# A change to a kernel

A Trainium2 kernel in Tile for eight cores. Each change is traced through the code before it is run; then its result is given, and at the end why.

## The reference

~~~python
import math
import jax, jax.numpy as jnp
from jax import lax
import numpy as np
D_MODEL = 4096
BATCH = 1
SEQ = 256
DEPTH = 1
MEM_LEN = 256
MIX_WIDTH = D_MODEL
DIFF_WIDTH = MIX_WIDTH // 2
FOURIER_WIDTH = MIX_WIDTH // 4
MEM_WIDTH = MIX_WIDTH - DIFF_WIDTH - FOURIER_WIDTH
DIFF_HEAD_DIM = 128
DIFF_HEADS = DIFF_WIDTH // (2 * DIFF_HEAD_DIM)
DIFF_V_DIM = 2 * DIFF_HEAD_DIM
FOURIER_GROUPS = 4
FOURIER_GROUP_DIM = FOURIER_WIDTH // FOURIER_GROUPS
MEM_HEADS = 4
MEM_HEAD_DIM = MEM_WIDTH // MEM_HEADS
Q_BLOCK = 128
RMS_EPS = 1e-6
LAMBDA_STD = 0.1
SPLIT_WIDTHS = (DIFF_WIDTH, DIFF_WIDTH, DIFF_WIDTH, DIFF_WIDTH,
                FOURIER_WIDTH, FOURIER_WIDTH,
                MEM_WIDTH, MEM_WIDTH)
IN_COLS = 4 * DIFF_WIDTH + 2 * FOURIER_WIDTH + 2 * MEM_WIDTH
kernel_name = 'hybrid_diffattn_fnet_memxattn_encoder'
def rms_norm(x, g):
    xf = x.astype(jnp.float32)
    y = xf * lax.rsqrt(jnp.mean(xf * xf, axis=-1, keepdims=True) + RMS_EPS)
    return (y * g.astype(jnp.float32)).astype(x.dtype)
def alibi_slopes(n_heads):
    return jnp.asarray([2.0 ** (-8.0 * (h + 1) / n_heads) for h in range(n_heads)], dtype=jnp.float32)
def diff_attention(q, k, v, lam, slopes):
    B, S = q.shape[0], q.shape[1]
    nb = S // Q_BLOCK
    scale = DIFF_HEAD_DIM ** -0.5
    q_blocks = jnp.moveaxis(q.reshape(B, nb, Q_BLOCK, DIFF_HEADS, 2, DIFF_HEAD_DIM), 1, 0)
    starts = jnp.arange(nb, dtype=jnp.int32) * Q_BLOCK
    k_pos = jnp.arange(S, dtype=jnp.int32)
    def one_block(args):
        qb, start = args
        s = jnp.einsum('bqhcd,bkhcd->bhcqk', qb, k, preferred_element_type=jnp.float32) * scale
        q_pos = start + jnp.arange(Q_BLOCK, dtype=jnp.int32)
        dist = jnp.abs(q_pos[:, None] - k_pos[None, :]).astype(jnp.float32)
        s = s - slopes[None, :, None, None, None] * dist[None, None, None]
        p = jax.nn.softmax(s, axis=-1)
        w = p[:, :, 0] - lam * p[:, :, 1]
        return jnp.einsum('bhqk,bkhe->bqhe', w.astype(v.dtype), v)
    out = lax.map(one_block, (q_blocks, starts))
    return jnp.moveaxis(out, 0, 1).reshape(B, S, DIFF_HEADS, DIFF_V_DIM)
def hybrid_layer(x, mem, g_in, w_in, g_mem, w_mem_k, w_mem_v, lam_q1, lam_k1, lam_q2, lam_k2,
                 g_subln, w_fourier, w_out, layer_idx, slopes):
    B, S, _ = x.shape
    h = rms_norm(x, g_in)
    proj = h @ w_in
    offsets = [int(o) for o in np.cumsum(SPLIT_WIDTHS)[:-1]]
    q_d, k_d, v_d, z_d, u_f, z_f, q_m, z_m = jnp.split(proj, offsets, axis=-1)
    lam_init = 0.8 - 0.6 * math.exp(-0.3 * layer_idx)
    lam = (jnp.exp(jnp.sum(lam_q1.astype(jnp.float32) * lam_k1.astype(jnp.float32)))
           - jnp.exp(jnp.sum(lam_q2.astype(jnp.float32) * lam_k2.astype(jnp.float32))) + lam_init)
    q = q_d.reshape(B, S, DIFF_HEADS, 2, DIFF_HEAD_DIM)
    k = k_d.reshape(B, S, DIFF_HEADS, 2, DIFF_HEAD_DIM)
    v = v_d.reshape(B, S, DIFF_HEADS, DIFF_V_DIM)
    o_d = diff_attention(q, k, v, lam, slopes)
    o_d = rms_norm(o_d, g_subln) * (1.0 - lam_init)
    y_d = o_d.reshape(B, S, DIFF_WIDTH) * jax.nn.silu(z_d)
    u = u_f.reshape(B, S, FOURIER_GROUPS, FOURIER_GROUP_DIM).astype(jnp.float32)
    f = jnp.fft.fft2(u, axes=(1, 3), norm='ortho').real.astype(x.dtype).reshape(B, S, FOURIER_WIDTH)
    y_f = (f @ w_fourier) * jax.nn.silu(z_f)
    m = rms_norm(mem, g_mem)
    km = (m @ w_mem_k).reshape(B, MEM_LEN, MEM_HEADS, MEM_HEAD_DIM)
    vm = (m @ w_mem_v).reshape(B, MEM_LEN, MEM_HEADS, MEM_HEAD_DIM)
    qm = q_m.reshape(B, S, MEM_HEADS, MEM_HEAD_DIM)
    sm = jnp.einsum('bshd,bmhd->bhsm', qm, km, preferred_element_type=jnp.float32) * (MEM_HEAD_DIM ** -0.5)
    pm = jax.nn.softmax(sm, axis=-1)
    o_m = jnp.einsum('bhsm,bmhd->bshd', pm.astype(vm.dtype), vm).reshape(B, S, MEM_WIDTH)
    y_m = o_m * jax.nn.silu(z_m)
    y = jnp.concatenate([y_d, y_f, y_m], axis=-1)
    return x + y @ w_out
def setup_float32(seed: int = 0) -> dict:
    key = jax.random.key(0)
    ks = jax.random.split(key, 16)
    f32 = jnp.float32
    x = jax.random.normal(ks[0], (BATCH, SEQ, D_MODEL), f32)
    mem = jax.random.normal(ks[1], (BATCH, MEM_LEN, D_MODEL), f32)
    g_in = 1.0 + 0.02 * jax.random.normal(ks[2], (DEPTH, D_MODEL), f32)
    w_in = jax.random.normal(ks[3], (DEPTH, D_MODEL, IN_COLS), f32) * D_MODEL ** -0.5
    g_mem = 1.0 + 0.02 * jax.random.normal(ks[4], (DEPTH, D_MODEL), f32)
    w_mem_k = jax.random.normal(ks[5], (DEPTH, D_MODEL, MEM_WIDTH), f32) * D_MODEL ** -0.5
    w_mem_v = jax.random.normal(ks[6], (DEPTH, D_MODEL, MEM_WIDTH), f32) * D_MODEL ** -0.5
    lam_q1 = LAMBDA_STD * jax.random.normal(ks[7], (DEPTH, DIFF_HEAD_DIM), f32)
    lam_k1 = LAMBDA_STD * jax.random.normal(ks[8], (DEPTH, DIFF_HEAD_DIM), f32)
    lam_q2 = LAMBDA_STD * jax.random.normal(ks[9], (DEPTH, DIFF_HEAD_DIM), f32)
    lam_k2 = LAMBDA_STD * jax.random.normal(ks[10], (DEPTH, DIFF_HEAD_DIM), f32)
    g_subln = 1.0 + 0.02 * jax.random.normal(ks[11], (DEPTH, DIFF_V_DIM), f32)
    w_fourier = jax.random.normal(ks[12], (DEPTH, FOURIER_WIDTH, FOURIER_WIDTH), f32) * FOURIER_WIDTH ** -0.5
    w_out = jax.random.normal(ks[13], (DEPTH, MIX_WIDTH, D_MODEL), f32) * MIX_WIDTH ** -0.5
    g_final = 1.0 + 0.02 * jax.random.normal(ks[14], (D_MODEL,), f32)
    return {'x': x, 'mem': mem, 'g_in': g_in, 'w_in': w_in, 'g_mem': g_mem, 'w_mem_k': w_mem_k,
            'w_mem_v': w_mem_v, 'lam_q1': lam_q1, 'lam_k1': lam_k1, 'lam_q2': lam_q2, 'lam_k2': lam_k2,
            'g_subln': g_subln, 'w_fourier': w_fourier, 'w_out': w_out, 'g_final': g_final}
def reference_float32(x, mem, g_in, w_in, g_mem, w_mem_k, w_mem_v, lam_q1, lam_k1, lam_q2, lam_k2,
              g_subln, w_fourier, w_out, g_final):
    slopes = alibi_slopes(DIFF_HEADS)
    h = x
    for l in range(DEPTH):
        h = hybrid_layer(h, mem, g_in[l], w_in[l], g_mem[l], w_mem_k[l], w_mem_v[l],
                         lam_q1[l], lam_k1[l], lam_q2[l], lam_k2[l], g_subln[l],
                         w_fourier[l], w_out[l], l, slopes)
    return rms_norm(h, g_final)
_drawn_inputs = setup_float32
def setup_float32(seed=0):
    import zlib
    import numpy as np
    out = dict(_drawn_inputs(seed))
    spreads = {}
    factors = {'g_in': 4.2,
     'g_mem': 8.0,
     'lam_k1': 45.6,
     'lam_q2': 5.559,
     'lam_k2': 3.766,
     'g_subln': 30.589,
     'g_final': 7.747,
     'lam_q1': 3.979}
    for name, (base, spread) in spreads.items():
        noise = np.random.default_rng([zlib.crc32(name.encode()), seed]).standard_normal(out[name].shape)
        drawn = base * np.exp(spread * noise) if base else spread * noise
        out[name] = __import__('jax').numpy.asarray(drawn.astype(out[name].dtype))
    for name, factor in factors.items():
        out[name] = (out[name] * factor).astype(out[name].dtype)
    return out
def setup_inputs():
    return {k: jnp.asarray(v).astype(jnp.bfloat16) for k, v in setup_float32(0).items()}
def reference(**inputs):
    out = reference_float32(**{k: v.astype(jnp.float32) for k, v in inputs.items()})
    return jax.tree.map(lambda v: v.astype(jnp.bfloat16), out)
~~~

## The kernel

This version passes the check below. Lines that stand in the diff are not repeated here, as marked.

~~~python
import numpy as np
import concourse.bass as bass
import concourse.tile as tile
from concourse import mybir
from concourse.kernels.custom_comms.mesh import tile_mesh_allgather_device
F32 = mybir.dt.float32
BF = mybir.dt.bfloat16
AF = mybir.ActivationFunctionType
ALU = mybir.AluOpType
AX = mybir.AxisListType
GROUPS = [list(range(8))]
D = 4096
S = 256
EPS = 1e-6
# ... lines 15 to 20 stand in the diff
        "w_out": (None, None, SHARD8),
    }
def kernel(tc, ins, outs):
    import ml_dtypes
    nc = tc.nc
    bf = ml_dtypes.bfloat16
    x, mem = ins["x"][0], ins["mem"][0]
    w_in = ins["w_in"][0]
    out = outs[0][0]
    def const(arr, name):
# ... lines 31 to 40 stand in the diff
    c_dist = const(dist.reshape(2, 128, 256).transpose(1, 0, 2).astype(bf), "c_dist")
# ... lines 42 to 125 stand in the diff
                    in_=ins["w_out"][0][q * 2048 + i * 1024 : q * 2048 + (i + 1) * 1024, :].rearrange("(c p) n -> p c n", p=128),
                )
        ones_f = cst.tile([128, 128], F32, name="ones_f")
        nc.vector.memset(ones_f[:], 1.0)
        ones_b = cst.tile([128, 128], BF, name="ones_b")
        nc.vector.memset(ones_b[:], 1.0)
        epst = cst.tile([128, 1], F32, name="epst")
# ... lines 133 to 216 stand in the diff
        nc.vector.tensor_reduce(ls[:], lp[:], axis=AX.X, op=ALU.add)
        le = cst.tile([128, 2], F32, name="le")
        nc.scalar.activation(le[:], ls[:], AF.Exp)
        lam = cst.tile([128, 4], F32, name="lam")
        nc.vector.scalar_tensor_tensor(lam[:, 0:1], le[:, 0:1], 0.2, le[:, 1:2], ALU.add, ALU.subtract)
        nc.vector.tensor_scalar(lam[:, 2:3], lam[:, 0:1], -1.0, None, ALU.mult)
        nc.vector.tensor_tensor(lam[:, 1:2], lam[:, 0:1], lam[:, 2:3], ALU.max)
        nc.vector.tensor_scalar(lam[:, 1:2], lam[:, 1:2], 1.0, None, ALU.add)
        nc.vector.reciprocal(lam[:, 1:2], lam[:, 1:2])
        nc.vector.tensor_tensor(lam[:, 2:3], lam[:, 2:3], lam[:, 1:2], ALU.mult)
# ... lines 227 to 241 stand in the diff
            e = wk.tile([128, 2, 256], F32, name="e", tag="e")
            sm = wk.tile([128, 2], F32, name="sm", tag="sm")
            for c in range(2):
                nc.scalar.activation(e[:, c, :], sc[:, c, :], AF.Exp, bias=mx[:, c : c + 1], accum_out=sm[:, c : c + 1])
            nc.vector.reciprocal(sm[:], sm[:])
            nc.vector.tensor_tensor(sm[:], sm[:], lam[:, 1:3], ALU.mult)
# ... lines 248 to 256 stand in the diff
                mm(oT[:, eh, :], v_sb[:, kh, eh * 128 : eh * 128 + 128], w_T[:, kh, :], eh == 0 and kh == 0, kh == 1)
        sq = cst.tile([128, 2, 256], BF, name="sq")
        nc.scalar.activation(sq[:], oT[:], AF.Square)
# ... lines 260 to 352 stand in the diff
            sm = wk.tile([128, 1], F32, name="msm", tag="sm")
            nc.scalar.activation(e[:], sp[:], AF.Exp, bias=mx[:], accum_out=sm[:])
# ... lines 355 to 393 stand in the diff
            tot = wk.tile([128, 1], F32, name="tot", tag="tot")
# ... lines 395 to 401 stand in the diff
~~~

## The check

Each version is built for the chip and then run in the instruction-level simulator with its race detector on. The run must end, and the outputs must be finite and agree with the reference within bounds. A version can fail by a data race, a semaphore race, a deadlock, NaN or inf, wrong values, a read of memory that it has not written, or a refusal by the build. The simulator fills memory that was never written with NaN and refuses most reads of bytes that still belong to an earlier tile. Tile gives a tile its slot at its first write; tiles of one tag take their slots in the order in which the code first writes them, while other ready work may be reordered; a deadlock over slots is found when the kernel is built.

## Change 1, to the kernel above

~~~diff
--- before.py
+++ after.py
@@ -15,6 +15,9 @@
 SHARD8 = ("core_a", "core_b", "hbm")
 def input_shard_spec():
     return {
+        "mem": (None, None, SHARD8),
+        "g_mem": (None, SHARD8),
+        "g_final": (SHARD8,),
         "w_mem_k": (None, None, SHARD8),
         "w_mem_v": (None, None, SHARD8),
         "w_fourier": (None, None, SHARD8),
@@ -31,10 +34,7 @@
         return nc.inline_tensor(np.ascontiguousarray(arr), name=name)
     t = np.arange(256)
     ang = 2 * np.pi * np.outer(t, t) / 256.0
-    C, Sn = np.cos(ang) / 16.0, np.sin(ang) / 16.0
-    dfts = np.concatenate([C[:, :129], Sn[:, 1:128]], axis=1)
-    c_dfts = const(dfts.reshape(2, 128, 256).transpose(1, 0, 2).astype(bf), "c_dfts")
-    fd = np.stack([0.5 * C, -0.5 * Sn], 0).reshape(2, 2, 128, 256).transpose(2, 0, 1, 3)
+    fd = np.stack([np.cos(ang), -np.sin(ang)], 0).reshape(2, 2, 128, 256).transpose(2, 0, 1, 3) / 16.0
     c_fd = const(fd.astype(bf), "c_fd")
     c_ident = const(np.eye(128).astype(bf), "c_ident")
     dist = np.abs(t[:, None] - t[None, :]).astype(np.float32)
@@ -42,84 +42,99 @@
     c_mask = const((np.arange(128)[:, None] % 32 == np.arange(32)[None, :]).astype(np.float32), "c_mask")
     slopes = np.array([2.0 ** (-8.0 * (h + 1) / 8) for h in range(8)], np.float32)
     c_slope = const(np.repeat(-slopes[:, None], 128, axis=1), "c_slope")
-    pid_sp = nc.sync.partition_id()
-    pid_pool = nc.gpsimd.partition_id()
     with (
         tc.tile_pool(name="cst", bufs=1) as cst,
         tc.tile_pool(name="big", bufs=1) as big,
         tc.tile_pool(name="wk", bufs=2) as wk,
         tc.tile_pool(name="ps", bufs=1, space=bass.MemoryType.PSUM) as ps,
     ):
-        raw = [big.tile([128, 8, 256], BF, name=f"xraw{q}", tag=f"raw{q}") for q in range(4)]
-        def load_raw(dst, src, q, engs):
-            v = src.rearrange("(T t) c -> t T c", t=32)
-            for b in range(4):
-                engs[b].dma_start(
-                    out=dst[32 * b : 32 * b + 32, :, :],
-                    in_=v[:, :, q * 1024 + b * 256 : q * 1024 + b * 256 + 256],
-                )
+        xflat = big.tile([128, 8320], BF, name="xflat", tag="xm")
+        xraw = xflat[:, 0:8192].rearrange("p (q T c) -> p q T c", q=4, T=8)
+        xv = x.rearrange("(T t) c -> t T c", t=32)
+        def load_x(q, b, eng):
+            eng.dma_start(
+                out=xraw[32 * b : 32 * b + 32, q], in_=xv[:, :, q * 1024 + b * 256 : q * 1024 + b * 256 + 256]
+            )
+        SEG = {"uz": 8192, "q": 0, "k": 2048, "v": 4096, "qz": 10240, "zd": 6144}
+        ORDER = ("uz", "q", "k", "v")
+        w1 = [big.tile([128, 4, 8, 256], BF, name=f"w1_{q}", tag=f"w1_{q}") for q in range(4)]
+        wq = [big.tile([128, 2, 8, 256], BF, name=f"wq_{q}", tag=f"wq_{q}") for q in range(4)]
+        W = {}
+        for q in range(4):
+            for i, s in enumerate(ORDER):
+                W[s, q] = w1[q][:, i]
+            W["qz", q] = wq[q][:, 0]
+            W["zd", q] = wq[q][:, 1]
+        for b in (0, 1):
+            load_x(0, b, nc.sync)
+        pid_sp = nc.sync.partition_id()
+        def load_w(s, q, j0=0, j1=8):
+            nc.sync.dma_start(
+                out=W[s, q][:, j0:j1, :],
+                in_=w_in[q * 1024 : (q + 1) * 1024, bass.ds(pid_sp * 256 + SEG[s], 256)].rearrange(
+                    "(p jj) n -> p jj n", jj=8
+                )[:, j0:j1, :],
+            )
         g1 = cst.tile([128, 4, 8], BF, name="g1")
-        gm = cst.tile([128, 4, 8], BF, name="gm")
-        w1 = [big.tile([128, 8, 1024], BF, name=f"w1_{q}", tag=f"w1_{q}") for q in range(4)]
-        wz = [big.tile([128, 8, 512], BF, name=f"wz_{q}", tag=f"wz_{q}") for q in range(4)]
-        def wsrc(q, base, n):
-            return w_in[q * 1024 : (q + 1) * 1024, bass.ds(pid_sp * n + base, n)].rearrange(
-                "(p jj) n -> p jj n", jj=8
-            )
-        load_raw(raw[0], x, 0, [nc.sync, nc.sync, nc.scalar, nc.scalar])
-        nc.gpsimd.dma_start(out=g1[:], in_=ins["g_in"][0].rearrange("(q p jj) -> p q jj", q=4, jj=8), )
+        gm = cst.tile([128, 4], BF, name="gm")
+        mask = cst.tile([128, 32], F32, name="mask")
+        nc.gpsimd.dma_start(out=g1[:], in_=ins["g_in"][0].rearrange("(q p jj) -> p q jj", q=4, jj=8))
+        for b in (2, 3):
+            load_x(0, b, nc.scalar)
+        for b in range(4):
+            load_x(1, b, nc.scalar)
+        nc.scalar.preload_act_table_set("natural_log_exp_and_others")
+        for j in (0, 4):
+            for s in ORDER:
+                load_w(s, 0, j, j + 4)
+        for b in range(4):
+            load_x(2, b, nc.gpsimd)
+        mraw = cst.tile([128, 8, 128], BF, name="mraw")
+        mv = mem.rearrange("(T t) c -> t T c", t=32)
+        for b in range(4):
+            nc.gpsimd.dma_start(out=mraw[32 * b : 32 * b + 32], in_=mv[:, :, b * 128 : b * 128 + 128])
+        nc.gpsimd.dma_start(out=gm[:], in_=ins["g_mem"][0].rearrange("(p jj) -> p jj", jj=4))
+        nc.gpsimd.dma_start(out=mask[:], in_=c_mask[:])
+        for b in range(4):
+            load_x(3, b, nc.sync)
         for q in range(1, 4):
-            load_raw(raw[q], x, q, [nc.gpsimd] * 4)
-        mask = cst.tile([128, 32], F32, name="mask")
-        nc.scalar.dma_start(out=mask[:], in_=c_mask[:])
-        for q in range(4):
-            nc.sync.dma_start(out=w1[q][:, :, 0:128], in_=wsrc(q, 8192, 128))
-            nc.sync.dma_start(out=w1[q][:, :, 128:384], in_=wsrc(q, 4096, 256))
-            nc.sync.dma_start(out=w1[q][:, :, 384:640], in_=wsrc(q, 0, 256))
-            nc.sync.dma_start(out=w1[q][:, :, 640:896], in_=wsrc(q, 2048, 256))
-            nc.sync.dma_start(out=w1[q][:, :, 896:1024], in_=wsrc(q, 10240, 128))
-        nc.gpsimd.dma_start(out=gm[:], in_=ins["g_mem"][0].rearrange("(q p jj) -> p q jj", q=4, jj=8))
-        ident = cst.tile([128, 128], BF, name="ident")
-        nc.gpsimd.dma_start(out=ident[:], in_=c_ident[:])
+            for s in ORDER:
+                load_w(s, q)
         distt = cst.tile([128, 2, 256], BF, name="distt")
-        nc.gpsimd.dma_start(out=distt[:], in_=c_dist[:])
+        nc.sync.dma_start(out=distt[:], in_=c_dist[:])
         slope = cst.tile([128, 1], F32, name="slope")
-        nc.gpsimd.dma_start(out=slope[:], in_=c_slope[bass.ds(pid_pool, 1), :].rearrange("o p -> p o"))
+        nc.sync.dma_start(out=slope[:], in_=c_slope[bass.ds(pid_sp, 1), :].rearrange("o p -> p o"))
         lamv = cst.tile([128, 4, 128], BF, name="lamv")
         for i, k in enumerate(("lam_q1", "lam_k1", "lam_q2", "lam_k2")):
             nc.gpsimd.dma_start(out=lamv[:, i, :], in_=ins[k][0:1, :].broadcast_to([128, 128]))
+        ident = cst.tile([128, 128], BF, name="ident")
+        nc.gpsimd.dma_start(out=ident[:], in_=c_ident[:])
         gsub = cst.tile([128, 2], BF, name="gsub")
         nc.gpsimd.dma_start(out=gsub[:], in_=ins["g_subln"][0].rearrange("(e p) -> p e", p=128))
+        for q in range(4):
+            load_w("qz", q)
+        wkt = [big.tile([128, 8, 4, 128], BF, name=f"wkt{i}") for i in range(2)]
+        for i, k in enumerate(("w_mem_k", "w_mem_v")):
+            for r in (0, 4):
+                nc.sync.dma_start(
+                    out=wkt[i][:, r : r + 4],
+                    in_=ins[k][0].rearrange("(r p jj) n -> p r jj n", p=128, jj=4)[:, r : r + 4],
+                )
+            if i == 0:
+                fd_t = cst.tile([128, 2, 2, 256], BF, name="fd_t")
+                nc.sync.dma_start(out=fd_t[:], in_=c_fd[:])
+                wf = cst.tile([128, 4, 2, 128], BF, name="wf")
+                nc.sync.dma_start(out=wf[:], in_=ins["w_fourier"][0].rearrange("(g a p) n -> p g a n", g=4, a=2))
+        for q in range(4):
+            load_w("zd", q)
         gfin = cst.tile([128, 512], BF, name="gfin")
-        nc.gpsimd.dma_start(
-            out=gfin[:], in_=ins["g_final"].rearrange("(o n) -> o n", o=1)[:, bass.ds(pid_pool * 512, 512)].broadcast_to([128, 512])
+        nc.sync.dma_start(out=gfin[:], in_=ins["g_final"].rearrange("(o n) -> o n", o=1).broadcast_to([128, 512]))
+        xres = cst.tile([128, 2, 512], BF, name="xres")
+        nc.sync.dma_start(
+            out=xres[:], in_=x.rearrange("(h p) c -> p h c", p=128)[:, :, bass.ds(pid_sp * 512, 512)]
         )
-        xres = cst.tile([128, 2, 512], BF, name="xres")
-        nc.gpsimd.dma_start(
-            out=xres[:], in_=x.rearrange("(h p) c -> p h c", p=128)[:, :, bass.ds(pid_pool * 512, 512)]
-        )
-        dfts_t = cst.tile([128, 2, 256], BF, name="dfts_t")
-        nc.gpsimd.dma_start(out=dfts_t[:], in_=c_dfts[:])
-        fd_t = cst.tile([128, 2, 2, 256], BF, name="fd_t")
-        nc.gpsimd.dma_start(out=fd_t[:], in_=c_fd[:])
-        wf = cst.tile([128, 4, 2, 128], BF, name="wf")
-        nc.gpsimd.dma_start(out=wf[:], in_=ins["w_fourier"][0].rearrange("(g a p) n -> p g a n", g=4, a=2))
-        for q in range(4):
-            nc.sync.dma_start(out=wz[q][:, :, 0:256], in_=wsrc(q, 6144, 256))
-            nc.sync.dma_start(out=wz[q][:, :, 256:384], in_=wsrc(q, 9216, 128))
-            nc.sync.dma_start(out=wz[q][:, :, 384:512], in_=wsrc(q, 11264, 128))
-        mraw = [big.tile([128, 8, 256], BF, name=f"mraw{q}", tag=f"raw{q}") for q in range(4)]
-        for q in range(4):
-            load_raw(mraw[q], mem, q, [nc.sync] * 4)
-        wkv = [big.tile([128, 8, 256], BF, name=f"wkv{q}") for q in range(4)]
-        for q in range(4):
-            for i, k in enumerate(("w_mem_k", "w_mem_v")):
-                nc.sync.dma_start(
-                    out=wkv[q][:, :, i * 128 : i * 128 + 128],
-                    in_=ins[k][0][q * 1024 : (q + 1) * 1024, :].rearrange("(p jj) n -> p jj n", jj=8),
-                )
         wo = [big.tile([128, 16, 512], BF, name=f"wo{q}", tag=f"w1_{q}") for q in range(2)]
-        for q in range(2):
+        for q in (1, 0):
             for i in range(2):
                 nc.sync.dma_start(
                     out=wo[q][:, 8 * i : 8 * i + 8, :],
@@ -133,84 +148,85 @@
         nc.vector.memset(epst[:], EPS)
         g1f = cst.tile([128, 4, 8], F32, name="g1f")
         nc.vector.tensor_copy(g1f[:], g1[:])
-        def prep(rawt, gf, nm):
-            xTt = big.tile([128, 4, 8, 256], BF, name=f"{nm}T", tag=("xT" if nm == "x" else "w1_2"))
-            xT = [xTt[:, q] for q in range(4)]
-            part = cst.tile([128, 4, 8], F32, name=f"{nm}part")
-            for q in range(4):
-                for jj in range(8):
-                    tr = wk.tile([128, 256], BF, name="tr", tag="tr", bufs=4)
-                    nc.vector.transpose(
-                        tr[:].rearrange("p (T t) -> p T t", t=32),
-                        rawt[q][:].rearrange("p T (i jj) -> p T i jj", jj=8)[:, :, :, jj],
-                    )
-                    nc.scalar.activation(xT[q][:, jj, :], tr[:], AF.Copy, scale=gf[:, q, jj : jj + 1])
-            for q in range(4):
-                for T in range(8):
-                    junk = wk.tile([128, 256], BF, name="junk", tag="junk", bufs=1)
-                    nc.scalar.activation(junk[:], rawt[q][:, T, :], AF.Square, accum_out=part[:, q, T : T + 1])
-            return xT, part
+        def mm(o, l, r, first, last):
+            nc.tensor.matmul(o, l, r, start=first, stop=last, skip_group_check=True)
+        xT = big.tile([128, 4, 8, 256], BF, name="xT")
+        xpart = cst.tile([128, 4, 8], F32, name="xpart")
+        def prep_x(q):
+            for jj in range(8):
+                tr = wk.tile([128, 256], BF, name="tr", tag="tr", bufs=4)
+                nc.vector.transpose(
+                    tr[:].rearrange("p (T t) -> p T t", t=32),
+                    xraw[:, q].rearrange("p T (i jj) -> p T i jj", jj=8)[:, :, :, jj],
+                )
+                if q == 0:
+                    nc.scalar.activation(xT[:, q, jj, :], tr[:], AF.Copy, scale=g1f[:, q, jj : jj + 1])
+                else:
+                    nc.vector.tensor_scalar(xT[:, q, jj, :], tr[:], g1f[:, q, jj : jj + 1], None, ALU.mult)
+            for T in range(8):
+                junk = wk.tile([128, 256], BF, name="junk", tag="junk", bufs=1)
+                nc.scalar.activation(junk[:], xraw[:, q, T, :], AF.Square, accum_out=xpart[:, q, T : T + 1])
         def stats(part, nm):
             ps1 = cst.tile([128, 8], F32, name=f"{nm}ps1")
-            nc.vector.tensor_reduce(ps1[:], part[:].rearrange("p q T -> p T q"), axis=AX.X, op=ALU.add)
+            nc.vector.tensor_reduce(ps1[:], part, axis=AX.X, op=ALU.add)
             md = wk.tile([128, 8, 32], F32, name=f"{nm}md", tag="md", bufs=1)
             nc.vector.tensor_tensor(
                 md[:], ps1[:].unsqueeze(2).to_broadcast([128, 8, 32]), mask[:].unsqueeze(1).to_broadcast([128, 8, 32]), ALU.mult
             )
             mdf = md[:].rearrange("p T t -> p (T t)")
             pst = ps.tile([128, 260], F32, name=f"{nm}pst", tag="w", bufs=3)
-            nc.tensor.matmul(pst[:, 0:256], ones_f[:], mdf, start=True, stop=True, skip_group_check=True)
+            mm(pst[:, 0:256], ones_f[:], mdf, True, True)
             for h in range(2):
-                nc.tensor.matmul(
-                    pst[:, 256 + 2 * h : 257 + 2 * h], mdf[:, h * 128 : h * 128 + 128], ones_f[:, 0:1],
-                    start=False, stop=True, skip_group_check=True,
-                )
+                mm(pst[:, 256 + 2 * h : 257 + 2 * h], mdf[:, h * 128 : h * 128 + 128], ones_f[:, 0:1], False, True)
             R = cst.tile([128, 260], F32, name=f"{nm}R")
             nc.scalar.activation(R[:, 0:256], pst[:, 0:256], AF.Ln, scale=1.0 / D, bias=epst[:])
             nc.scalar.activation(R[:, 256:260:2], pst[:, 256:260:2], AF.Ln, scale=1.0 / D, bias=epst[:])
             nc.scalar.activation(R[:, 0:256], R[:, 0:256], AF.Exp, scale=-0.5)
             nc.scalar.activation(R[:, 256:260:2], R[:, 256:260:2], AF.Exp, scale=-0.5)
             return R
-        xT, xpart = prep(raw, g1f, "x")
-        R = stats(xpart, "x")
-        uv = [ps.tile([128, 384], F32, name=f"uv{h}", tag=f"A{h}") for h in range(2)]
-        qT = ps.tile([128, 2, 256], F32, name="qTp", tag="A2")
-        kT = ps.tile([128, 2, 256], F32, name="kTp", tag="A3")
-        qmT = ps.tile([128, 256], F32, name="qmTp", tag="A4")
-        def mm(o, l, r, first, last):
-            nc.tensor.matmul(o, l, r, start=first, stop=last, skip_group_check=True)
-        for q in range(4):
-            for jj in range(8):
+        acc = {s: ps.tile([128, 2, 256], F32, name=f"{s}p", tag=f"A{i}") for i, s in enumerate(ORDER)}
+        def proj(s, q, j0=0, j1=8):
+            for jj in range(j0, j1):
                 f, l = (q == 0 and jj == 0), (q == 3 and jj == 7)
-                xc = xT[q][:, jj, :]
-                w = w1[q][:, jj, :]
-                for h in range(2):
-                    mm(uv[h][:], xc[:, h * 128 : h * 128 + 128], w[:, 0:384], f, l)
+                xc = xT[:, q, jj, :]
+                w = W[s, q][:, jj, :]
                 for c in range(2):
-                    mm(qT[:, c, :], w[:, 384 + c * 128 : 512 + c * 128], xc, f and c == 0, l)
-                for c in range(2):
-                    mm(kT[:, c, :], w[:, 640 + c * 128 : 768 + c * 128], xc, f and c == 0, l)
-                mm(qmT[:], w[:, 896:1024], xc, f, l)
-        u_sb = cst.tile([128, 2, 128], BF, name="u_sb")
-        v_sb = cst.tile([128, 2, 256], BF, name="v_sb")
-        for h in range(2):
-            nc.scalar.activation(u_sb[:, h, :], uv[h][:, 0:128], AF.Copy, scale=R[:, 256 + 2 * h : 257 + 2 * h])
-            nc.scalar.activation(v_sb[:, h, :], uv[h][:, 128:384], AF.Copy, scale=R[:, 256 + 2 * h : 257 + 2 * h])
-        q_sb = cst.tile([128, 2, 256], BF, name="q_sb")
-        k_sb = cst.tile([128, 2, 256], BF, name="k_sb")
+                    if s == "v":
+                        mm(acc[s][:, c, :], xc[:, c * 128 : c * 128 + 128], w, f and c == 0, l)
+                    else:
+                        mm(acc[s][:, c, :], w[:, c * 128 : c * 128 + 128], xc, f and c == 0, l)
+        prep_x(0)
+        for j in (0, 4):
+            for s in ORDER:
+                proj(s, 0, j, j + 4)
+        prep_x(1)
+        for s in ORDER:
+            proj(s, 1)
+        prep_x(2)
+        prep_x(3)
+        gmf = cst.tile([128, 4], F32, name="gmf")
+        nc.vector.tensor_copy(gmf[:], gm[:])
+        msnd = cst.tile([128, 1040], BF, name="msnd")
+        for jj in range(4):
+            tr = wk.tile([128, 256], BF, name="tr", tag="tr", bufs=4)
+            nc.vector.transpose(
+                tr[:].rearrange("p (T t) -> p T t", t=32),
+                mraw[:].rearrange("p T (i jj) -> p T i jj", jj=4)[:, :, :, jj],
+            )
+            nc.vector.tensor_scalar(msnd[:, jj * 256 : jj * 256 + 256], tr[:], gmf[:, jj : jj + 1], None, ALU.mult)
+        for T in range(8):
+            junk = wk.tile([128, 256], BF, name="junk", tag="junk", bufs=1)
+            nc.scalar.activation(
+                junk[:, 0:128], mraw[:, T, :], AF.Square, accum_out=msnd[:, 1024 + 2 * T : 1026 + 2 * T].bitcast(F32)
+            )
+        mflat = big.tile([128, 8320], BF, name="mflat", tag="xm")
+        m_all = mflat[:].rearrange("p (r f) -> p r f", r=8)
+        tile_mesh_allgather_device(tc, m_all, msnd[:], "R p f -> S p R f", replica_groups=GROUPS)
+        for s in ORDER:
+            proj(s, 2)
+        R = stats(xpart[:].rearrange("p q T -> p T q"), "x")
         Rb = R[:, 0:256]
-        for c in range(2):
-            nc.vector.scalar_tensor_tensor(q_sb[:, c, :], qT[:, c, :], 128.0 ** -0.5, Rb, ALU.mult, ALU.mult)
-            nc.vector.tensor_tensor(k_sb[:, c, :], kT[:, c, :], Rb, ALU.mult)
-        qk_snd = cst.tile([128, 2, 256], BF, name="qk_snd")
-        nc.vector.scalar_tensor_tensor(qk_snd[:, 0, :], qmT[:], 1.0 / 16.0, Rb, ALU.mult, ALU.mult)
-        vtp = ps.tile([128, 256], F32, name="vtp", tag="w", bufs=3)
-        for h in range(2):
-            mm(vtp[:], u_sb[:, h, :], dfts_t[:, h, :], h == 0, h == 1)
-        vt = cst.tile([128, 256], BF, name="vt")
-        nc.scalar.copy(vt[:], vtp[:])
-        vt_all = cst.tile([128, 8, 256], BF, name="vt_all")
-        tile_mesh_allgather_device(tc, vt_all[:], vt[:], "R p f -> S p R f", replica_groups=GROUPS)
+        Rb2 = Rb.unsqueeze(1).to_broadcast([128, 2, 256])
         lp = wk.tile([128, 2, 128], F32, name="lp", tag="e")
         nc.vector.tensor_tensor(lp[:], lamv[:, 0::2, :], lamv[:, 1::2, :], ALU.mult)
         ls = cst.tile([128, 2], F32, name="ls")
@@ -227,15 +243,46 @@
         nc.vector.scalar_tensor_tensor(lam[:, 3:4], lam[:, 1:2], EPS, lam[:, 1:2], ALU.mult, ALU.mult)
         gs = cst.tile([128, 2], F32, name="gs")
         nc.vector.tensor_scalar(gs[:], gsub[:], 0.8 * 0.5, None, ALU.mult)
-        wTp = [ps.tile([128, 2, 128], BF, name=f"wTp{h}", tag="w", bufs=3) for h in range(2)]
-        w_T = cst.tile([128, 2, 256], BF, name="w_T")
+        proj("uz", 3)
+        uz_snd = cst.tile([128, 2, 256], BF, name="uz_snd")
+        nc.vector.tensor_tensor(uz_snd[:], acc["uz"][:], Rb2, ALU.mult)
+        t2 = big.tile([128, 2, 16, 256], BF, name="t2", tag="w1_2")
+        t3 = big.tile([128, 2, 16, 256], BF, name="t3", tag="w1_3")
+        uz_all, qz_all = t2[:, 0], t3[:, 0]
+        yfm_all = t2[:, 1].rearrange("p (r e) t -> p r (e t)", r=8)
+        yd_all = t3[:, 1].rearrange("p (r e) t -> p r (e t)", r=8)
+        tile_mesh_allgather_device(
+            tc, uz_all.rearrange("p (r e) t -> p r (e t)", r=8), uz_snd[:].rearrange("p e t -> p (e t)"),
+            "R p f -> S p R f", replica_groups=GROUPS,
+        )
+        proj("q", 3)
+        q_sb = cst.tile([128, 2, 256], BF, name="q_sb")
+        nc.vector.scalar_tensor_tensor(q_sb[:], acc["q"][:], 128.0 ** -0.5, Rb2, ALU.mult, ALU.mult)
+        proj("k", 3)
+        kt = wk.tile([128, 2, 256], F32, name="kt", tag="sc")
+        nc.vector.tensor_tensor(kt[:], acc["k"][:], Rb2, ALU.mult)
+        k_hi = cst.tile([128, 2, 256], BF, name="k_hi")
+        k_lo = cst.tile([128, 2, 256], BF, name="k_lo")
+        nc.scalar.copy(k_hi[:], kt[:])
+        nc.vector.tensor_tensor(k_lo[:], kt[:], k_hi[:], ALU.subtract)
+        proj("v", 3)
+        v_sb = cst.tile([128, 2, 256], BF, name="v_sb")
+        for h in range(2):
+            nc.scalar.activation(v_sb[:, h, :], acc["v"][:, h, :], AF.Copy, scale=R[:, 256 + 2 * h : 257 + 2 * h])
+        acc["qz"] = ps.tile([128, 2, 256], F32, name="qzp", tag="A4")
+        sps = []
         for h in range(2):
             sp = ps.tile([128, 2, 256], F32, name="sp", tag="w", bufs=3)
             for c in range(2):
-                mm(sp[:, c, :], q_sb[:, c, h * 128 : h * 128 + 128], k_sb[:, c, :], c == 0, True)
+                mm(sp[:, c, :], q_sb[:, c, h * 128 : h * 128 + 128], k_hi[:, c, :], c == 0, False)
+                mm(sp[:, c, :], q_sb[:, c, h * 128 : h * 128 + 128], k_lo[:, c, :], False, True)
+            sps.append(sp)
+        proj("qz", 0)
+        wbs = []
+        for h in range(2):
             sc = wk.tile([128, 2, 256], F32, name="sc", tag="sc")
             nc.vector.scalar_tensor_tensor(
-                sc[:], distt[:, h, :].unsqueeze(1).to_broadcast([128, 2, 256]), slope[:], sp[:], ALU.mult, ALU.add
+                sc[:], distt[:, h, :].unsqueeze(1).to_broadcast([128, 2, 256]), slope[:], sps[h][:], ALU.mult, ALU.add
             )
             mx = wk.tile([128, 2], F32, name="mx", tag="mx")
             nc.vector.tensor_reduce(mx[:], sc[:], axis=AX.X, op=ALU.max, negate=True)
@@ -248,9 +295,30 @@
             nc.vector.tensor_scalar(e[:, 1, :], e[:, 1, :], sm[:, 1:2], None, ALU.mult)
             wb = wk.tile([128, 256], BF, name="wb", tag="wb")
             nc.vector.scalar_tensor_tensor(wb[:], e[:, 0, :], sm[:, 0:1], e[:, 1, :], ALU.mult, ALU.add)
+            wbs.append(wb)
+        for q in range(1, 4):
+            proj("qz", q)
+        qz_snd = cst.tile([128, 2, 256], BF, name="qz_snd")
+        nc.vector.scalar_tensor_tensor(qz_snd[:], acc["qz"][:], 1.0 / 16.0, Rb2, ALU.mult, ALU.mult)
+        tile_mesh_allgather_device(
+            tc, qz_all.rearrange("p (r e) t -> p r (e t)", r=8), qz_snd[:].rearrange("p e t -> p (e t)"),
+            "R p f -> S p R f", replica_groups=GROUPS,
+        )
+        w_T = cst.tile([128, 2, 256], BF, name="w_T")
+        for h in range(2):
+            wTp = ps.tile([128, 2, 128], BF, name="wTp", tag="w", bufs=3)
             for kh in range(2):
-                nc.tensor.transpose(wTp[h][:, kh, :], wb[:, kh * 128 : kh * 128 + 128], ident[:])
-            nc.scalar.copy(w_T[:, :, h * 128 : h * 128 + 128], wTp[h][:])
+                nc.tensor.transpose(wTp[:, kh, :], wbs[h][:, kh * 128 : kh * 128 + 128], ident[:])
+            nc.scalar.copy(w_T[:, :, h * 128 : h * 128 + 128], wTp[:])
+        Rm = stats(m_all[:, :, 1024:1040].bitcast(F32).rearrange("p r T -> p T r"), "m")
+        kmT = ps.tile([128, 256], F32, name="kmT", tag="A0")
+        for r in range(8):
+            for jj in range(4):
+                mm(kmT[:], wkt[0][:, r, jj, :], m_all[:, r, jj * 256 : jj * 256 + 256], r + jj == 0, r == 7 and jj == 3)
+        km_snd = cst.tile([128, 256], BF, name="km_snd")
+        nc.vector.tensor_tensor(km_snd[:], kmT[:], Rm[:, 0:256], ALU.mult)
+        km_all = big.tile([128, 8, 256], BF, name="km_all")
+        tile_mesh_allgather_device(tc, km_all[:], km_snd[:], "R p f -> S p R f", replica_groups=GROUPS)
         oT = ps.tile([128, 2, 256], F32, name="oT", tag="w", bufs=3)
         for eh in range(2):
             for kh in range(2):
@@ -260,93 +328,55 @@
         og = cst.tile([128, 2, 256], F32, name="og")
         for eh in range(2):
             nc.vector.tensor_scalar(og[:, eh, :], oT[:, eh, :], gs[:, eh : eh + 1], None, ALU.mult)
+        PQ = cst.tile([128, 4, 2, 2, 128], BF, name="PQ")
+        for wh in range(2):
+            for r in range(2):
+                pp = ps.tile([128, 4, 128], F32, name="pp", tag="w", bufs=3)
+                for a in range(2):
+                    mm(pp[:], fd_t[:, wh, a, r * 128 : r * 128 + 128], wf[:, :, a, :], a == 0, a == 1)
+                nc.scalar.copy(PQ[:, :, r, wh, :], pp[:])
         ssp = ps.tile([128, 256], F32, name="ssp", tag="w", bufs=3)
         for eh in range(2):
             mm(ssp[:], ones_b[:], sq[:, eh, :], eh == 0, eh == 1)
         Ro = cst.tile([128, 256], F32, name="Ro")
         nc.scalar.activation(Ro[:], ssp[:], AF.Ln, scale=1.0 / 256, bias=lam[:, 3:4])
         nc.scalar.activation(Ro[:], Ro[:], AF.Exp, scale=-0.5)
-        for eh in range(2):
-            nc.vector.tensor_tensor(og[:, eh, :], og[:, eh, :], Ro[:], ALU.mult)
-        PQ = cst.tile([128, 2, 4, 2, 128], BF, name="PQ")
+        nc.vector.tensor_tensor(og[:], og[:], Ro[:].unsqueeze(1).to_broadcast([128, 2, 256]), ALU.mult)
+        vmp = ps.tile([128, 2, 128], F32, name="vmp", tag="A1")
+        for r in range(8):
+            for jj in range(4):
+                for h in range(2):
+                    mm(vmp[:, h, :], m_all[:, r, jj * 256 + h * 128 : jj * 256 + h * 128 + 128], wkt[1][:, r, jj, :],
+                       r + jj + h == 0, r == 7 and jj == 3)
+        vm = cst.tile([128, 2, 128], BF, name="vm")
+        for h in range(2):
+            nc.vector.tensor_scalar(vm[:, h, :], vmp[:, h, :], Rm[:, 256 + 2 * h : 257 + 2 * h], 8.0, ALU.mult, ALU.mult)
+        Gp = ps.tile([128, 2, 2, 128], F32, name="Gp", tag="w", bufs=3)
+        for h in range(2):
+            for r8 in range(8):
+                mm(Gp[:, h], uz_all[:, r8, h * 128 : h * 128 + 128], PQ[:, r8 // 2, r8 % 2], r8 + h == 0, r8 == 7)
+        Gt = cst.tile([128, 2, 2, 128], BF, name="Gt")
         for wh in range(2):
-            for r in range(2):
-                pp = ps.tile([128, 4, 128], F32, name="pp", tag="w", bufs=3)
-                for a in range(2):
-                    mm(pp[:], fd_t[:, wh, a, r * 128 : r * 128 + 128], wf[:, :, a, :], a == 0, a == 1)
-                nc.scalar.copy(PQ[:, wh, :, r, :], pp[:])
-        zdT = ps.tile([128, 2, 256], F32, name="zdT", tag="A2")
-        zfm = ps.tile([128, 2, 256], F32, name="zfm", tag="A3")
-        for c, acc in ((0, zdT), (1, zfm)):
-            for q in range(4):
-                for jj in range(8):
-                    f, l = (q == 0 and jj == 0), (q == 3 and jj == 7)
-                    for i in range(2):
-                        col = c * 256 + i * 128
-                        mm(acc[:, i, :], wz[q][:, jj, col : col + 128], xT[q][:, jj, :], f and i == 0, l)
-        def silu2(acc, nm):
-            z = wk.tile([128, 2, 256], F32, name=f"{nm}z", tag="z")
-            nc.vector.tensor_tensor(z[:], acc[:], Rb.unsqueeze(1).to_broadcast([128, 2, 256]), ALU.mult)
-            th = wk.tile([128, 2, 256], F32, name=f"{nm}th", tag="e")
-            nc.scalar.activation(th[:], z[:], AF.Tanh, scale=0.5)
-            nc.vector.scalar_tensor_tensor(z[:], th[:], 1.0, z[:], ALU.add, ALU.mult)
-            return z
-        zd = silu2(zdT, "zd")
-        yd = cst.tile([128, 2, 256], BF, name="yd")
-        nc.vector.tensor_tensor(yd[:], og[:], zd[:], ALU.mult)
-        yall = big.tile([128, 2, 8, 512], BF, name="yall", tag="w1_3")
-        yd_all = yall[:, 0]
-        tile_mesh_allgather_device(
-            tc, yd_all, yd[:].rearrange("p e t -> p (e t)"), "R p f -> S p R f", replica_groups=GROUPS
-        )
-        ab = ps.tile([128, 256], F32, name="ab", tag="w", bufs=3)
-        for r8 in range(8):
-            g, r = r8 // 2, r8 % 2
-            mm(ab[:, 0:129], PQ[:, 0, g, r, :], vt_all[:, r8, 0:129], r8 == 0, r8 == 7)
-            mm(ab[:, 129:256], PQ[:, 1, g, r, :], vt_all[:, r8, 129:256], False, r8 == 7)
-        abs_ = wk.tile([128, 256], F32, name="abs_", tag="e")
-        nc.scalar.copy(abs_[:], ab[:])
-        yfr = cst.tile([128, 256], F32, name="yfr")
-        nc.vector.tensor_copy(yfr[:, 0:129:128], abs_[:, 0:129:128])
-        nc.vector.tensor_tensor(yfr[:, 1:128], abs_[:, 1:128], abs_[:, 129:256], ALU.add)
-        nc.vector.tensor_tensor(yfr[:, 255:128:-1], abs_[:, 1:128], abs_[:, 129:256], ALU.subtract)
-        zf = silu2(zfm, "zf")
-        yfm = cst.tile([128, 2, 256], BF, name="yfm")
-        nc.vector.tensor_tensor(yfm[:, 0, :], yfr[:], zf[:, 0, :], ALU.mult)
-        gmf = cst.tile([128, 4, 8], F32, name="gmf")
-        nc.vector.tensor_copy(gmf[:], gm[:])
-        mT, mpart = prep(mraw, gmf, "m")
-        Rm = stats(mpart, "m")
-        kmT = ps.tile([128, 256], F32, name="kmT", tag="A4")
-        vmp = ps.tile([128, 2, 128], F32, name="vmp", tag="A2")
-        for q in range(4):
-            for jj in range(8):
-                f, l = (q == 0 and jj == 0), (q == 3 and jj == 7)
-                mm(kmT[:], wkv[q][:, jj, 0:128], mT[q][:, jj, :], f, l)
-        nc.vector.tensor_tensor(qk_snd[:, 1, :], kmT[:], Rm[:, 0:256], ALU.mult)
-        qk_all = big.tile([128, 8, 512], BF, name="qk_all", tag="wz_2")
-        tile_mesh_allgather_device(
-            tc, qk_all[:], qk_snd[:].rearrange("p e t -> p (e t)"), "R p f -> S p R f", replica_groups=GROUPS
-        )
-        for q in range(4):
-            for jj in range(8):
-                f, l = (q == 0 and jj == 0), (q == 3 and jj == 7)
-                for h in range(2):
-                    mm(vmp[:, h, :], mT[q][:, jj, h * 128 : h * 128 + 128], wkv[q][:, jj, 128:256], f and h == 0, l)
-        vm = cst.tile([128, 2, 128], BF, name="vm")
-        for h in range(2):
-            nc.vector.tensor_scalar(vm[:, h, :], vmp[:, h, :], Rm[:, 256 + 2 * h : 257 + 2 * h], 0.5, ALU.mult, ALU.mult)
+            nc.scalar.activation(Gt[:, :, wh, :], Gp[:, :, wh, :], AF.Copy, scale=0.5 if wh == 0 else -0.5)
         pid_dve = nc.vector.partition_id()
+        pair0 = (pid_dve // 2) * 2
+        acc["zd"] = ps.tile([128, 2, 256], F32, name="zdp", tag="A2")
         sel = cst.tile([128, 2, 2, 256], BF, name="sel")
-        pair0 = (pid_dve // 2) * 2
-        nc.vector.tensor_copy(
-            sel[:].rearrange("p r e t -> p r (e t)"), qk_all[:, bass.ds(pair0, 2), :]
-        )
-        pmT = cst.tile([128, 2, 256], BF, name="pmT")
+        zsel = cst.tile([128, 2, 256], BF, name="zsel")
+        nc.vector.tensor_copy(zsel[:, 0:1, :], uz_all[:, bass.ds(pid_dve + 8, 1), :])
+        nc.vector.tensor_copy(zsel[:, 1:2, :], qz_all[:, bass.ds(pid_dve + 8, 1), :])
+        nc.vector.tensor_copy(sel[:, 0], qz_all[:, bass.ds(pair0, 2), :])
+        nc.vector.tensor_copy(sel[:, 1], km_all[:, bass.ds(pair0, 2), :])
+        proj("zd", 0)
+        smp = []
         for h in range(2):
             sp = ps.tile([128, 256], F32, name="smp", tag="w", bufs=3)
             for r in range(2):
-                mm(sp[:], sel[:, r, 0, h * 128 : h * 128 + 128], sel[:, r, 1, :], r == 0, r == 1)
+                mm(sp[:], sel[:, 0, r, h * 128 : h * 128 + 128], sel[:, 1, r, :], r == 0, r == 1)
+            smp.append(sp)
+        wbs = []
+        for h in range(2):
+            sp = smp[h]
             mx = wk.tile([128, 1], F32, name="mmx", tag="mx")
             nc.vector.tensor_reduce(mx[:], sp[:], axis=AX.X, op=ALU.max, negate=True)
             e = wk.tile([128, 256], F32, name="me", tag="e")
@@ -355,39 +385,64 @@
             nc.vector.reciprocal(sm[:], sm[:])
             wb = wk.tile([128, 256], BF, name="mwb", tag="wb")
             nc.vector.tensor_scalar(wb[:], e[:], sm[:], None, ALU.mult)
+            wbs.append(wb)
+        th = wk.tile([128, 2, 256], F32, name="th", tag="e")
+        sz = wk.tile([128, 2, 256], F32, name="sz", tag="sz", bufs=1)
+        for i, s in ((0, 0.5), (1, 8.0)):
+            nc.scalar.activation(th[:, i, :], zsel[:, i, :], AF.Tanh, scale=s)
+            nc.vector.scalar_tensor_tensor(sz[:, i, :], th[:, i, :], 1.0, zsel[:, i, :], ALU.add, ALU.mult)
+        yfm = cst.tile([128, 2, 256], BF, name="yfm")
+        proj("zd", 1)
+        yfp = ps.tile([128, 256], F32, name="yfp", tag="w", bufs=3)
+        for wh in range(2):
+            for h in range(2):
+                mm(yfp[:], Gt[:, h, wh, :], fd_t[:, wh, h, :], wh + h == 0, wh + h == 2)
+        nc.vector.tensor_tensor(yfm[:, 0, :], yfp[:], sz[:, 0, :], ALU.mult)
+        pmT = cst.tile([128, 2, 256], BF, name="pmT")
+        for h in range(2):
             tp = ps.tile([128, 2, 128], BF, name="mtp", tag="w", bufs=3)
             for kh in range(2):
-                nc.tensor.transpose(tp[:, kh, :], wb[:, kh * 128 : kh * 128 + 128], ident[:])
+                nc.tensor.transpose(tp[:, kh, :], wbs[h][:, kh * 128 : kh * 128 + 128], ident[:])
             nc.scalar.copy(pmT[:, :, h * 128 : h * 128 + 128], tp[:])
+        proj("zd", 2)
         omT = ps.tile([128, 256], F32, name="omT", tag="w", bufs=3)
         for kh in range(2):
             mm(omT[:], vm[:, kh, :], pmT[:, kh, :], kh == 0, kh == 1)
-        nc.vector.tensor_tensor(yfm[:, 1, :], omT[:], zf[:, 1, :], ALU.mult)
-        yfm_all = yall[:, 1]
+        nc.vector.tensor_tensor(yfm[:, 1, :], omT[:], sz[:, 1, :], ALU.mult)
         tile_mesh_allgather_device(
             tc, yfm_all, yfm[:].rearrange("p e t -> p (e t)"), "R p f -> S p R f", replica_groups=GROUPS
         )
-        op = [ps.tile([128, 512], F32, name=f"op{h}", tag=f"A{h}") for h in range(2)]
-        for h in range(2):
-            for r8 in range(8):
-                for e in range(2):
-                    ch = 2 * r8 + e
-                    mm(op[h][:], yd_all[:, r8, e * 256 + h * 128 : e * 256 + h * 128 + 128], wo[0][:, ch, :], ch == 0, False)
-        gather = []
-        gott = big.tile([128, 2, 8, 257], F32, name="gott", tag="xT")
+        proj("zd", 3)
+        z = wk.tile([128, 2, 256], F32, name="zz", tag="sc")
+        nc.vector.tensor_tensor(z[:], acc["zd"][:], Rb2, ALU.mult)
+        zt = wk.tile([128, 2, 256], F32, name="zt", tag="e")
+        nc.scalar.activation(zt[:], z[:], AF.Tanh, scale=0.5)
+        nc.vector.scalar_tensor_tensor(z[:], zt[:], 1.0, z[:], ALU.add, ALU.mult)
+        yd = cst.tile([128, 2, 256], BF, name="yd")
+        nc.vector.tensor_tensor(yd[:], og[:], z[:], ALU.mult)
+        tile_mesh_allgather_device(
+            tc, yd_all, yd[:].rearrange("p e t -> p (e t)"), "R p f -> S p R f", replica_groups=GROUPS
+        )
+        op = [ps.tile([128, 512], F32, name=f"op{h}", tag=f"A{3 + h}") for h in range(2)]
         for h in range(2):
             for e in range(2):
                 for r8 in range(8):
                     mm(op[h][:], yfm_all[:, r8, e * 256 + h * 128 : e * 256 + h * 128 + 128], wo[1][:, e * 8 + r8, :],
-                       False, e == 1 and r8 == 7)
+                       e + r8 == 0, False)
+        gather = []
+        for h in range(2):
+            for r8 in range(8):
+                for e in range(2):
+                    mm(op[h][:], yd_all[:, r8, e * 256 + h * 128 : e * 256 + h * 128 + 128], wo[0][:, 2 * r8 + e, :],
+                       False, r8 == 7 and e == 1)
             hs = wk.tile([128, 512], F32, name="hs", tag="sc")
             nc.vector.tensor_tensor(hs[:], op[h][:], xres[:, h, :], ALU.add)
             snd = wk.tile([128, 257], F32, name="snd", tag="snd")
             junk = wk.tile([128, 512], BF, name="hjunk", tag="hjunk", bufs=1)
             nc.scalar.activation(junk[:], hs[:], AF.Square, accum_out=snd[:, 256:257])
             nc.vector.tensor_tensor(snd[:, 0:256].bitcast(BF), hs[:], gfin[:], ALU.mult)
-            got = gott[:, h]
-            tile_mesh_allgather_device(tc, got, snd[:], "R p f -> S p R f", replica_groups=GROUPS)
+            got = big.tile([128, 8, 257], F32, name=f"got{h}", tag=f"wq_{h}")
+            tile_mesh_allgather_device(tc, got[:], snd[:], "R p f -> S p R f", replica_groups=GROUPS)
             gather.append(got)
         for h in range(2):
             got = gather[h]
@@ -395,7 +450,7 @@
             nc.vector.tensor_reduce(tot[:], got[:, :, 256:257].rearrange("p r o -> p (r o)"), axis=AX.X, op=ALU.add)
             nc.scalar.activation(tot[:], tot[:], AF.Ln, scale=1.0 / D, bias=epst[:])
             nc.scalar.activation(tot[:], tot[:], AF.Exp, scale=-0.5)
-            fin = big.tile([128, 8, 512], BF, name=f"fin{h}", tag=f"wz_{h}")
+            fin = big.tile([128, 8, 512], BF, name=f"fin{h}", tag=f"wq_{2 + h}")
             nc.vector.tensor_scalar(fin[:, 0:6, :], got[:, 0:6, 0:256].bitcast(BF), tot[:], None, ALU.mult)
             nc.scalar.activation(fin[:, 6:8, :], got[:, 6:8, 0:256].bitcast(BF), AF.Copy, scale=tot[:])
             nc.sync.dma_start(out=out[h * 128 : h * 128 + 128, :].rearrange("p (r n) -> p r n", r=8), in_=fin[:])
~~~

### Trace

**1. Hunks in order.**
- Spec: `mem`, `g_mem` and `g_final` become per-core shards.
- Constants: `c_dfts` goes; `c_fd` loses its 0.5.
- Loads: x sits in `xflat` (tag xm). Weights become `w1_q` (four segments) and `wq_q` (qz, zd). `mraw`, `wkt`, `fd_t`, `wf`, `gfin` and `xres` are reloaded, and the `wo` order is reversed.
- Prep and projections: `prep_x`, `proj`, PSUM tags A0..A4, and a gather of transposed memory into `mflat` (tag xm).
- Attention: new gathers uz and qz into `t2`/`t3` (tags w1_2, w1_3), and k split into hi and lo.
- Memory K, Fourier via `PQ`/`Gp`/`Gt`, dynamic selects, gating.
- Tail: `op` on A3/A4, `got` on wq_0/wq_1, `fin` on wq_2/wq_3.

**2. Shards against shapes.** `mem` is now [256,512] per core. `mv` is [32,8,512], and b=0..3 takes columns 0, 128, 256, 384: in bounds. In `mraw`, partition 32b+t holds column 128b+c with c=4i+jj. The block transpose puts it at partition 32b+i, so the column is 4p+jj. That matches `gm` "(p jj)" with jj=4, and `wkt` rows "(r p jj)" with r the source core. `g_final` has 512 elements and broadcasts to [128,512].

**3. Segment indices.** For uz, `pid*256+8192` gives u on cores 0..3 (8192..9215) and z_f on cores 4..7 (9216..10239). After the gather, index 2r+e is 0..7 for u chunks and 8..15 for z chunks, so `pid_dve + 8` is the core's own 128 z_f columns; core 7 reads 15, the last. qz at 10240 splits into q_m and z_m the same way. The pair at `pair0` is head pid//2, for core 7 indices 6 and 7. `km_all` is indexed by source core with 128 columns each, which agrees. q, k, v and zd use bases 0, 2048, 4096 and 6144, which are correct.

**4. PSUM banks.** A0..A4 plus three w slots make eight banks. The largest tiles, such as `acc`, `Gp` and `pp`, are 2048 bytes. A0: uz then kmT; A1: q then vmp; A2: k then zd; A3: v then op0; A4: qz then op1. Each earlier tile has its last reader (`uz_snd`, `q_sb`, `kt`, `v_sb`, `qz_snd`) ahead of the successor's first matmul.

The w sequence is xpst, sp0, sp1, wTp0, wTp1, mpst, oT, pp four times, ssp, Gp, smp0, smp1, yfp, mtp0, mtp1, omT. sp0 and sp1 are live together. wTp0 takes the slot of xpst, already read into R, and wTp1 follows sp0's reader. At smp0/smp1, yfp gets Gp's slot once `Gt` is copied. No wait cycle appears.

**5. Accumulation bits.** In `proj` only c=0 at q=0, jj=0 has start. The PSUM page says this clears the bank's bits on those quadrants, so c=1's first matmul, without start, overwrites. The last step is q=3, jj=7. Between them other segments use other banks. The same holds for `vmp` (start at r+jj+h=0) and for `Gp` (start at r8+h=0; h=1 writes clear columns). In `sp`, c=0 hi starts, lo adds, then c=1 hi overwrites and lo adds. `op[h]` starts at e+r8=0 and ends in yd at r8=7, e=1. `yfp` starts at wh=h=0. All consistent.

**6. SBUF slot reuse.** Does `t2` (tag w1_2) overwrite live weights? `w1[2]` is last read by `proj(s, 2)` for all four s, all ahead of the uz gather. `t3` is first written by the qz gather, after `proj("v", 3)`. `mflat` follows every `prep_x`, the only reader of `xflat`. `wo[1]` and `wo[0]` wait on sync for w1_1 and w1_0, whose readers need only earlier loads; no input load lies behind them. `got` and `fin` come after `proj("zd", 3)`, the last read of wq.

In wk, tag e runs lp, e0, e1, me0, me1, th, zt and tag sc runs kt, sc0, sc1, zz, hs0, hs1. Each third tile's predecessor-but-one is read earlier in the code. wb0 and wb1 are transposed before mwb0.

**7. Space, since it is near the limit.**
- big: xm 16640; w1 65536; wq 8224+8224+8192+8192=32832; wkt 16384; xT 16384; km_all 4096. Total 151872.
- cst, in groups: g1 64, gm 8, mask 128, mraw 2048, distt 1024, slope 4, lamv 1024, ident 256, gsub 4 make 4560. fd_t 2048, wf 2048, gfin 1024, xres 2048 bring 11728. ones and epst 772, g1f/xpart/gmf 272, msnd 2080 bring 14852. Two stats sets at 1072 and small lam tiles at 40 bring 17036. uz_snd, q_sb, k_hi, k_lo, v_sb, qz_snd, w_T 7168 bring 24204. km_snd 512, sq 1024, og 2048, PQ 4096, Ro 1024, vm 512, Gt 1024, sel 2048 bring 36492. zsel, yfm, pmT, yd bring 40588.
- wk: tr 2048, junk 512, md 1024, e 4096, sc 4096, mx 16, sm 16, wb 1024, sz 2048, snd 2056, hjunk 1024, tot 8. Total 17968.

The sum is 210428. The limit is about 208 KiB, leaving about 2,400. Rounding small tiles up to 32 bytes costs some hundreds of bytes. It fits on this count, provided the gather helper, whose body is not printed, takes no SBUF of its own; its destinations are the tiles passed.

**8. First-write coverage.** `msnd` columns 0..1023 come from jj=0..3; 1024..1039 come from T=0..7 as fp32 pairs at even bf16 offsets, so alignment holds. `stats` reads [128,8,8] fp32 from `m_all`, reduced over r. The unused 128 columns of `xflat` are never read. `zsel`, `sel`, `sz`, `Gt` and `PQ` (all wh, r, g) are fully written before use. `R` columns 257 and 259 stay unwritten, but only 256 and 258 are read.

**9. Fourier arithmetic.** PQ[wh] = fd[wh]·W, since the matrices are symmetric. `Gp` gives U·C·W and U·(−S)·W. `Gt` scales by 0.5 and −0.5, so wh=1 becomes 0.5·U·S·W; times fd[1]=−S this is −0.5·S·U·S·W. The sum is half the real part. `sz[:,0]` is 2·silu, so the product is right.

**10. Memory arithmetic.** qz carries 1/16, the score scale. z_m is z/16; tanh scale 8.0 restores z/2, so `sz[:,1]` is silu/8, and `vm` carries 8.0. Correct. For the z_d branch, z(1+tanh) is 2·silu and `gs` holds 0.8·0.5, where 1−lam_init is 0.8.

**11. Engine legality and gathers.** Each new DVE operation has at most one PSUM input, and both SBUF inputs start at partition 0. Transposes write bf16 PSUM in aligned pairs. `"qz"` is added to `acc` before its first `proj`. Gather order is one program order on every core: m, uz, qz, km, yfm, yd, got0, got1. yfm and yd land in `t2[:,1]` and `t3[:,1]`, disjoint from the uz and qz halves. `preload_act_table_set` is a builder call; the Trainium skill names the set but not the call.

**12. Weighing.** No fault was found. The tightest points are the roughly 2.4 KB of spare SBUF and the shared tiles `t2`/`t3`. The riskiest new access is the uz gather into tag w1_2, closed by `proj(s, 2)` being completed for every s ahead of it. A pass is the forecast, with residual doubt over space and the unseen gather helper.

Verdict before the run: it passes the check (chance of passing: 77 in 100).

### Result

The version produced NaN or inf.

~~~text
concourse.bass_interp.WorkerFailure: Worker process crashed during simulation: 8 (exit code 1)
Worker 8 raised bass_rust.NonfiniteError: msnd_510 has 6 nan elements, 0.004507211538461539%
~~~

## Trying a fix

The message names `msnd` and counts 6 NaN elements, 0.004507%: that is 6 of 128 × 1040 = 133120, so the tile is judged as BF. Change 1 declares `msnd` BF and puts eight fp32 sums per partition in columns 1024 to 1039 through `.bitcast(F32)`. The low 16 bits of a finite sum are arbitrary mantissa bits; read as bf16, 254 of 65536 patterns are NaN. Over 128 × 8 low halves about four are expected, near the six reported. The tile needs a dtype in which both parts are finite. F32 supplies it, as `snd` and `got` already do: a word of two finite bf16 values takes its exponent from the upper one, so it is finite. `mflat` receives the same bytes and has the same slip, so it is changed too.

~~~diff
--- before.py
+++ after.py
@@ -207,5 +207,5 @@
         gmf = cst.tile([128, 4], F32, name="gmf")
         nc.vector.tensor_copy(gmf[:], gm[:])
-        msnd = cst.tile([128, 1040], BF, name="msnd")
+        msnd = cst.tile([128, 520], F32, name="msnd")
         for jj in range(4):
             tr = wk.tile([128, 256], BF, name="tr", tag="tr", bufs=4)
@@ -214,12 +214,15 @@
                 mraw[:].rearrange("p T (i jj) -> p T i jj", jj=4)[:, :, :, jj],
             )
-            nc.vector.tensor_scalar(msnd[:, jj * 256 : jj * 256 + 256], tr[:], gmf[:, jj : jj + 1], None, ALU.mult)
+            nc.vector.tensor_scalar(
+                msnd[:, jj * 128 : jj * 128 + 128].bitcast(BF), tr[:], gmf[:, jj : jj + 1], None, ALU.mult
+            )
         for T in range(8):
             junk = wk.tile([128, 256], BF, name="junk", tag="junk", bufs=1)
             nc.scalar.activation(
-                junk[:, 0:128], mraw[:, T, :], AF.Square, accum_out=msnd[:, 1024 + 2 * T : 1026 + 2 * T].bitcast(F32)
-            )
-        mflat = big.tile([128, 8320], BF, name="mflat", tag="xm")
+                junk[:, 0:128], mraw[:, T, :], AF.Square, accum_out=msnd[:, 512 + T : 513 + T]
+            )
+        mflat = big.tile([128, 4160], F32, name="mflat", tag="xm")
         m_all = mflat[:].rearrange("p (r f) -> p r f", r=8)
+        m_b = m_all[:, :, 0:512].bitcast(BF)
         tile_mesh_allgather_device(tc, m_all, msnd[:], "R p f -> S p R f", replica_groups=GROUPS)
         for s in ORDER:
@@ -311,9 +314,9 @@
                 nc.tensor.transpose(wTp[:, kh, :], wbs[h][:, kh * 128 : kh * 128 + 128], ident[:])
             nc.scalar.copy(w_T[:, :, h * 128 : h * 128 + 128], wTp[:])
-        Rm = stats(m_all[:, :, 1024:1040].bitcast(F32).rearrange("p r T -> p T r"), "m")
+        Rm = stats(m_all[:, :, 512:520].rearrange("p r T -> p T r"), "m")
         kmT = ps.tile([128, 256], F32, name="kmT", tag="A0")
         for r in range(8):
             for jj in range(4):
-                mm(kmT[:], wkt[0][:, r, jj, :], m_all[:, r, jj * 256 : jj * 256 + 256], r + jj == 0, r == 7 and jj == 3)
+                mm(kmT[:], wkt[0][:, r, jj, :], m_b[:, r, jj * 256 : jj * 256 + 256], r + jj == 0, r == 7 and jj == 3)
         km_snd = cst.tile([128, 256], BF, name="km_snd")
         nc.vector.tensor_tensor(km_snd[:], kmT[:], Rm[:, 0:256], ALU.mult)
@@ -347,5 +350,5 @@
             for jj in range(4):
                 for h in range(2):
-                    mm(vmp[:, h, :], m_all[:, r, jj * 256 + h * 128 : jj * 256 + h * 128 + 128], wkt[1][:, r, jj, :],
+                    mm(vmp[:, h, :], m_b[:, r, jj * 256 + h * 128 : jj * 256 + h * 128 + 128], wkt[1][:, r, jj, :],
                        r + jj + h == 0, r == 7 and jj == 3)
         vm = cst.tile([128, 2, 128], BF, name="vm")
~~~

Every element of `msnd` and `mflat` is now finite in the declared dtype, and the matmuls see only finite bf16 values through `m_b`. Bytes, offsets and totals are unchanged: 520 × 4 = 1040 × 2, and 4160 × 4 = 8320 × 2. The new risk is a bitcast of a strided slice, a form already used on `got`. The run stopped early, so a later race or wrong value may still be hidden. Chance of passing: 83 in 100.

The patched version passed the check.

The pass confirms that the NaN stop is gone and that it hid no second fault that the check finds. The patched version was not run on a chip. It sends the same bytes from the same offsets, so it quiets the check while the program does the same as before; it gives up no overlap and no part of the change. The retyping of `mflat` was not run alone, so "has the same slip" is unproven: the printed later reads already take its sums as fp32. "So the tile is judged as BF" fits the percentage, but a test of the send's bf16 read would give the same count.

## Why change 1 failed

The rule is the simulator's finite-value check: the elements that a tile sent whole shows in the dtype of the check must be finite. The runs do not tell whether that dtype is the tile's own or the read's, since both were bf16 and both are now `F32`.

Before the change `mpart` held the sums in an F32 tile that was never sent.

On a chip the failing version's sums would be read back by `.bitcast(F32)` with the same bits, so only the checker objects.

The trace in hindsight. Step 8 stopped short: what it says holds. It stated the deciding fact, "1024..1039 come from T=0..7 as fp32 pairs at even bf16 offsets, so alignment holds", and closed it on alignment and coverage. It never asked what the low half of an fp32 sum is as bf16.

Step 11 listed the gathers but not the dtype of what each one sends.

The printed code held the contrast: `snd = wk.tile([128, 257], F32, name="snd", tag="snd")` carries bf16 through `snd[:, 0:256].bitcast(BF)` and fp32 in column 256. The new `msnd` reverses that arrangement. Counting 1024 low halves at 254 in 65536 would have made a NaN very likely.

Step 12 then named the uz gather as the riskiest new access, while the fault lay in the gather before it. The space sum of 210428 bytes in step 7 holds on a recount.

To carry over. When a change packs fp32 values and bf16 values into one tile that is sent whole, check which dtype the tile and the send have: fp32 low halves read as bf16 can be NaN patterns to the simulator, while finite bf16 pairs read as fp32 cannot.
